# A change to a kernel

A Trainium2 kernel in raw Bass. Each change is traced through the code before it is run; then its result is given, and at the end why.

## The inputs

From the reference program:

~~~python
D_MODEL = 1024
BATCH = 1
SEQ = 128
DEPTH = 2
DEC_BATCH = 1
DEC_SEQ = 256
PAST_LEN = 128
GRID_W = 64
N_EVEN = (DEPTH + 1) // 2
N_ODD = DEPTH // 2
CHUNK = 128
Q_BLOCK = 128
RET_HEADS = 4
RET_DK = 128
RET_DV = 128
ML_HEADS = 4
ML_DK = 128
ML_DV = 128
GQA_HEADS = 8
GQA_KV_HEADS = 2
GQA_HD = 64
DIFF_HEADS = 4
DIFF_DH = 64
ROPE_THETA = 10000.0
PEER_HEADS = 8
N_KEYS = 128
N_EXPERTS = N_KEYS * N_KEYS
PK_DIM = 256
PK_TOPK = 16
PEER_BLOCK = 128
N_MOD = 6
ALPHA = (2 * DEPTH) ** 0.25
BETA = (8 * DEPTH) ** -0.25
LN_EPS = 1e-5
RMS_EPS = 1e-6
EVEN_WIDTHS = (RET_HEADS * RET_DK, RET_HEADS * RET_DK, RET_HEADS * RET_DV, RET_HEADS * RET_DV,
               ML_HEADS * ML_DK, ML_HEADS * ML_DK, ML_HEADS * ML_DV, ML_HEADS * ML_DV, 4 * ML_HEADS)
EVEN_IN = sum(EVEN_WIDTHS)
EVEN_MIX = RET_HEADS * RET_DV + ML_HEADS * ML_DV
ODD_IN = sum(ODD_WIDTHS)
ODD_MIX = GQA_HEADS * GQA_HD + DIFF_HEADS * 2 * DIFF_DH
~~~

The reference program's inputs, by name, type and shape:

~~~text
x_prompt: float32 [1, 128, 1024]
x_sample: float32 [1, 256, 1024]
state_ret: float32 [1, 1, 2, 4, 128, 128]
state_mlstm_C: float32 [1, 1, 2, 4, 128, 128]
state_mlstm_n: float32 [1, 1, 2, 4, 128]
state_mlstm_m: float32 [1, 1, 2, 4]
cache_gqa_k: float32 [1, 1, 128, 2, 64]
cache_gqa_v: float32 [1, 1, 128, 2, 64]
cache_diff_k: float32 [1, 1, 128, 4, 2, 64]
cache_diff_v: float32 [1, 1, 128, 4, 128]
c: float32 [1, 1024]
c_ctx: float32 [1024]
ada_w: float32 [2, 1024, 6144]
ada_b: float32 [2, 6144]
ln_g: float32 [2, 2, 1024]
ln_b: float32 [2, 2, 1024]
even_w_in: float32 [1, 1024, 4112]
even_b_gate: float32 [1, 16]
ret_decay_logit: float32 [1, 2, 4]
ret_gn_g: float32 [1, 512]
ml_gn_g: float32 [1, 512]
even_w_out: float32 [1, 1024, 1024]
odd_w_in: float32 [1, 1024, 2304]
q_norm_g: float32 [1, 64]
k_norm_g: float32 [1, 64]
diff_lambda: float32 [1, 4, 64]
diff_subln_g: float32 [1, 128]
odd_w_out: float32 [1, 1024, 1024]
peer_w_q: float32 [2, 1024, 2048]
peer_sub_keys: float32 [2, 2, 128, 128]
peer_u: float32 [2, 16384, 1024]
peer_v: float32 [2, 16384, 1024]
~~~

## The kernel

This version passes the check below. Parts that the changes do not touch are left out, as marked.

~~~python
from contextlib import ExitStack
import math
import numpy as np
import concourse.bass as bass
from concourse import mybir
from concourse.alu_op_type import AluOpType as ALU
F32 = mybir.dt.float32
F32R = mybir.dt.float32r
BF16 = mybir.dt.bfloat16
F16 = mybir.dt.float16
U32 = mybir.dt.uint32
ACT = mybir.ActivationFunctionType
AX = mybir.AxisListType.X
P = 128
D = 1024
KB = D // P
TT = 3
T = TT * P
DEPTH = 2
N_MOD = 6
H = 4
HW = H * P
GQ_HEADS, KV_HEADS, HD = 8, 2, 64
# ... lines 24 to 27 left out
CH = 512
# ... lines 29 to 40 left out
COND = (0, 1, 1)
C_IDENT, C_IOTA, C_KEEPF, C_KEEPB, C_RELF, C_RELB = (P * n for n in range(6))
# ... lines 43 to 47 left out
class Steps:
    def __init__(self, eng, sem):
        self.eng, self.sem, self.n = eng, sem, 0
    def mark(self, ins):
        self.n += 1
        ins.then_inc(self.sem, 1)
    def wait(self):
        self.eng.wait_ge(self.sem, self.n)
# ... lines 56 to 58 left out
def build(nc, I, O):
# ... lines 60 to 69 left out
    def sb(st, name, shape, dt=F32):
        return st.enter_context(nc.sbuf_tensor(unique(name), shape, dt))
    def ps(st, name, shape, dt=F32):
        return st.enter_context(nc.psum_tensor(unique(name), shape, dt))
    def sem(st, name):
        s = nc.alloc_semaphore(unique(name))
        taken_sems.append(s)
        return s
    with top:
        X = sb(top, "X", [P, TT, D])
        CST = sb(top, "CST", [P, C_ALL])
        MOD = sb(top, "MOD", [P, DEPTH, N_MOD * KB, 2])
        CT = sb(top, "cond_t", [P, KB, 2])
        CTZ = sb(top, "cond_slots", [P, KB, 14])
        B = sb(top, "ada_b_t", [P, DEPTH * N_MOD * KB])
        GATE = sb(top, "GATE", [P, 2, D])
        LNC = sb(top, "ln_cols", [P, 2, DEPTH * 2, KB])
        FOLD = sb(top, "ln_fold", [P, 2, KB, 2])
        ROOM = -(-nc.sbuf_base // 32) * 32
        WD = nc.dram_tensor("spread_gates", [P, TD // TG, N_KEYS, TG], F32).ap()
        ident = CST[:, C_IDENT:C_IDENT + P]
# ... lines 91 to 104 left out
        def part_columns(pe, PM, ROW, PICK, row, part, turned):
            to = PM[:, part * 16:part * 16 + 16].rearrange("p (q c j) -> p c q j", q=4, c=2)
# ... lines 107 to 122 left out
        def even_project(first_ada, HT, HH, HL, W, w_in, QKT, RV, RG, MVA, MO, LI, FF, RT, rows, KR, MHR, MLR):
            DT, QD, KD, CD = RT
# ... lines 125 to 128 left out
            with ExitStack() as st:
# ... lines 130 to 139 left out
                SG = sb(st, "sigmoid", [P, 2, EVEN_CH])
# ... lines 141 to 145 left out
                E = sb(st, "cond_e", [P, KB, 2])
# ... lines 147 to 153 left out
                SU = EX[:, :, :].rearrange("p (d h) e -> p d h e", d=2)
# ... lines 155 to 157 left out
                QF = cols[:, 11 * P:15 * P].rearrange("p (d t l) -> p d t l", d=2, t=2)
# ... lines 159 to 167 left out
                PM = ps(st, "mod_ps", [P, N_MOD * KB * 2])
                PJ = ps(st, "proj_ps", [P, 4, CH])
# ... lines 170 to 185 left out
                    sem(st, n) for n in ("x_turned", "x_taken", "first_mod_made", "ht_made", "h_split"))
                aw_used, row_ready, turned, rows_zero, pick_made, gate_mod, cols_made, gate_rows, gate_taken = (
# ... lines 188 to 228 left out
                def _(pool):
                    pool.memset(GW[:, :, :], 0.0).then_inc(zeroed, 1)
                    pool.memset(GB[:, :], 0.0).then_inc(zeroed, 1)
                    pool.memset(MVA[:, :, :, P:P + 1], 1.0).then_inc(ones_done, 1)
                    pool.wait_ge(zeroed, 2)
                    pool.wait_ge(first_used, FIRST - 1)
                    for kind, at in enumerate((0, 64, 32, 96)):
                        pool.dma_start(GW[:, :, at:at + H], I["even_w_gate"][kind]).then_inc(gate_in, 16)
                        pool.dma_start(GB[at:at + H, :], I["even_b_gate"][kind]).then_inc(gate_in, 16)
                    pool.wait_ge(ones_done, 1)
                    pool.wait_ge(gates_done, 1)
                    pool.memset(M0[:, :], 0.0).then_inc(rows_zeroed, 1)
                    pool.memset(ONE[:, :], 1.0).then_inc(rows_zeroed, 1)
                    pool.memset(MM[:, :], 0.0).then_inc(rows_zeroed, 1)
                    pool.memset(BB[:, :], 0.0).then_inc(rows_zeroed, 1)
                    pool.memset(SM[:, :, :], 0.0).then_inc(rows_zeroed, 1)
                    pool.wait_ge(rows_zeroed, 5)
                    for d in range(2):
                        pool.dma_start(M0[32 * d:32 * d + H, :], I["state_m"][d]).then_inc(m_in, 16)
                    pool.wait_ge(gate_mod, 1)
                    pool.tensor_copy(COLS[:, :, :, :], MOD[:, 0, 2 * KB:3 * KB, :].unsqueeze(3).broadcast_to([P, KB, 2, P])).then_inc(cols_made, 1)
# ... lines 250 to 415 left out
                def _(act):
# ... lines 417 to 429 left out
                    def k_decayed(h):
# ... lines 431 to 435 left out
                        for i, (t, d) in enumerate(KINDS):
                            ins = act.activation(KR[:, i, :], PJ[:, 3, t * P:(t + 1) * P], ACT.Copy, scale=KD[:, d * H + h:d * H + h + 1])
# ... lines 438 to 452 left out
                    for g in range(PAIRS):
                        act.wait_ge(mod_made, g + 1)
                        for kb in (2 * g, 2 * g + 1):
                            act.wait_ge(xt_taken, kb + 1)
                            for c, at in enumerate((slice(0, P), slice(P, T))):
                                ins = act.activation(HT[:, kb, at], HT[:, kb, at], ACT.Identity, scale=MOD[:, 0, KB + kb, c:c + 1],
                                                     bias=MOD[:, 0, kb, c:c + 1])
# ... lines 460 to 473 left out
                    for n in range(NCH):
                        for i in range(items(n + 1) - items(n)):
                            item = items(n) + i
                            act.wait_ge(item_done, item + 1)
                            if n < NT:
                                act.activation(QKT[:, item, :], PJ[:, item % 4, 0:T], ACT.Copy,
                                               scale=P ** -0.5 if item // 4 % 2 else 1.0).then_inc(item_taken, 1)
# ... lines 481 to 546 left out
                def _(dve):
# ... lines 548 to 575 left out
                    def ret_decays(h):
# ... lines 577 to 581 left out
                        for d in range(2):
                            ins = dve.tensor_tensor(QF[:, d, :, :], QKT[:, h, P:T].rearrange("p (t l) -> p t l", t=2),
                                                    QD[:, d * H + h:d * H + h + 1, :].broadcast_to([P, 2, P]), ALU.mult)
                        ins.then_inc(q_dec, 1)
                    def ret_take(h):
# ... lines 587 to 590 left out
                        for d in range(2):
                            ins = dve.scalar_tensor_tensor(SU[:, d, h, :], S0[:, d, h, :], CD[:, d * H + h:d * H + h + 1],
# ... lines 593 to 644 left out
                    dve.tensor_reduce(PICK[:, :], ident.rearrange("p (j c) -> p c j", j=4), AX, ALU.add).then_inc(pick_made, 1)
                    for kb in range(KB):
                        dve.wait_ge(xt_done, kb + 1)
                        dve.tensor_copy(HT[:, kb, :], PJ[:, kb % 4, 0:T]).then_inc(xt_taken, 1)
# ... lines 649 to 653 left out
                    mods, sums = parts(MOD[:, 0, 0:2 * KB, :]), parts(PM[:, 0:4 * KB].rearrange("p (c j) -> p c j", j=2))
                    bias = B[:, 0:2 * KB].rearrange("p (a k) -> p a k", a=2)
                    for g in range(PAIRS):
# ... lines 657 to 661 left out
                        for kb in (2 * g, 2 * g + 1):
                            dve.wait_ge(ht_made, kb + 1)
                            v.seq(dve.tensor_copy(HH[:, kb, :], HT[:, kb, :]))
                            dve.tensor_tensor(HL[:, kb, :], HT[:, kb, :], HH[:, kb, :].bitcast(F32), ALU.subtract).then_inc(h_split, 1)
                        if g == 0:
                            low_part(1)
                    for n in range(NCH):
# ... lines 669 to 698 left out
                        if n == 6:
# ... lines 700 to 703 left out
                            v.wait()
# ... lines 705 to 709 left out
                        if n == 5:
                            dve.wait_ge(turned, 1)
# ... lines 712 to 714 left out
                    dve.wait_ge(turned, REST // 4)
# ... lines 716 to 722 left out
        def norm_apply(act, t, S, root_in, root_out, scaled, normed):
            act.wait_ge(root_in, t + 1)
            act.activation(S[2][:, t, 2:3], S[2][:, t, 2:3], ACT.Sqrt).then_inc(root_out, 1)
            act.wait_ge(scaled, t + 1)
            for half in range(2):
                x = X[:, t, half * CH:(half + 1) * CH]
                act.activation(x, x, ACT.Identity, scale=S[2][:, t, 2:3], bias=S[2][:, t, 3:4]).then_inc(normed, 1)
        def turn_tile(pe, PO, t, normed, turned):
            for half in range(2):
                pe.wait_ge(normed, 2 * t + half + 1)
                for kb in range(4):
                    at = (4 * half + kb) * P
                    mm = pe.transpose(PO[:, t, half, kb * P:(kb + 1) * P], X[:, t, at:at + P], ident)
                mm.then_inc(turned, 1)
        def fold_tile(act, PO, HT, t, turned, taken, halves=1):
            c = COND[t]
            for half in range(halves):
                act.wait_ge(turned, 2 * t + half + 1)
                for kb in range(4):
                    ins = act.activation(HT[:, t, 4 * half + kb, :], PO[:, t, half, kb * P:(kb + 1) * P], ACT.Identity,
                                         scale=FOLD[:, 0, 4 * half + kb, c:c + 1], bias=FOLD[:, 1, 4 * half + kb, c:c + 1])
            ins.then_inc(taken, 1)
        def split_tile(dve, v, PO, HT, HH, HL, t, turned, taken):
            at, c = slice(t * P, (t + 1) * P), COND[t]
            dve.wait_ge(turned, 2 * t + 2)
            for kb in range(4, KB):
                v.mark(dve.tensor_scalar(HT[:, t, kb, :], PO[:, t, 1, (kb - 4) * P:(kb - 3) * P], FOLD[:, 0, kb, c:c + 1],
                                         FOLD[:, 1, kb, c:c + 1], ALU.mult, ALU.add))
            v.wait()
# ... lines 752 to 783 stand in the diff
            to = f if stay else x
            v.seq(dve.tensor_tensor(f, f, GATE[:, COND[t], at], ALU.mult))
            v.seq(dve.scalar_tensor_tensor(to, x, ALPHA, f, ALU.mult, ALU.add))
            v.seq(dve.bn_stats(S[1][:, half, :], to))
        def norm_root(dve, v, t, S, root_in):
            v.seq(dve.bn_aggr(S[2][:, t, 0:2], S[1][:, :, :].rearrange("p a b -> p (a b)")))
            dve.tensor_scalar_add(S[2][:, t, 2:3], S[2][:, t, 1:2], LN_EPS).then_inc(root_in, 1)
        def norm_scale(dve, v, t, S, root_out, scaled):
            dve.wait_ge(root_out, t + 1)
            v.seq(dve.reciprocal(S[2][:, t, 2:3], S[2][:, t, 2:3]))
            dve.tensor_scalar(S[2][:, t, 3:4], S[2][:, t, 0:1], S[2][:, t, 2:3], -1.0, ALU.mult, ALU.mult).then_inc(scaled, 1)
            dve.wait_ge(scaled, t + 1)
        def restore_x(pool, LN, row_in, step, done):
            pool.wait_ge(row_in, 32)
            for t in range(TT):
                pool.tensor_tensor(X[:, t, :], X[:, t, :], LN[:, 0, :], ALU.mult).then_inc(step, 1)
                pool.wait_ge(step, t + 1)
# ... lines 801 to 812 stand in the diff
                ML = nc.alloc_sbuf_tensor_at(unique("mix_lo"), [P, TT, KB, P], F32R, offset=at)[:, :, :, :]
                WHC = sb(st, "w_out_hi", [P, 4, CH], F32R)[:, :, :]
                WL = nc.alloc_sbuf_tensor_at(unique("w_out_lo"), [P, 2, KB, CH], F32R, offset=w_at)[:, :, :, :]
# ... lines 816 to 821 left out
                PF = ps(st, "f_ps", [P, TT, 2, CH])
                normed, x_turned, x_taken, scaled = (sem(st, n) for n in ("normed", "x_turned", "x_taken", "scaled"))
                (row_in, v_step, root_in, root_out, hr_in, hr_out, mix_ready, turned, mix_hi, taken, w_hi, w_lo, ret_first, ret_done, f_done) = (
                    sem(st, n) for n in ("rows_in", "v_step", "root_in", "root_out", "hr_in", "hr_out", "mix_ready", "turned", "mix_hi_ready",
                                         "taken", "w_hi_ready", "w_lo_ready", "ret_first_done", "ret_done", "f_done"))
# ... lines 827 to 833 left out
                def _(sp):
                    load_ahead(sp, ahead)
                    sp.wait_ge(ret_done, 1)
                    load_ahead(sp, behind)
                @block.tensor
                def _(pe):
                    def turn_mix(t):
                        pe.wait_ge(mix_ready, t + 1)
                        if t >= 2:
                            pe.wait_ge(taken, t - 1)
                        for h in range(H):
                            mm = pe.transpose(PT[:, t % 2, h * P:(h + 1) * P], MIX[:, t, h, :], ident)
                        mm.then_inc(turned, 1)
                    def products(t, n, k):
                        if t == 0 and k % 2 == 0:
                            pe.wait_ge(w_lo, PIECES.index((n, k)) + 1)
                        to = slice(t * P, (t + 1) * P)
                        hi, lo = (MHR[:, k, to], MLR[:, t, k, :]) if k < H else (MH[:, k - H, to], ML[:, t, k - H, :])
                        for part, (m, w) in enumerate(((hi, high(n, k)), (hi, WL[:, n, k:k + 1, :]), (lo, high(n, k)))):
                            mm = pe.matmul(PF[:, t, n, :], m, w.rearrange("p a n -> p (a n)"),
                                           start=(k == 0 and part == 0), stop=(k == KB - 1 and part == 2), skip_group_check=True)
                        return mm
                    def first_products():
                        to = slice(0, P)
                        for part, (m, w) in enumerate(((MHR[:, :, to], WH[0, 0]), (MLR[:, 0], WH[0, 0]), (MHR[:, :, to], WL[:, 0]))):
                            for k in range(H):
                                if part == 2 and k % 2 == 0:
                                    pe.wait_ge(w_lo, PIECES.index((0, k)) + 1)
                                pe.matmul(PF[:, 0, 0, :], m[:, k, :], w[:, k, :], start=(k == 0 and part == 0), stop=False, skip_group_check=True)
                    for n in range(2):
                        for t in range(TT):
                            if (n, t) == (0, 0):
                                first_products()
                                continue
                            for k in range(H):
                                mm = products(t, n, k)
# ... lines 870 to 894 stand in the diff
                        n, k = PIECES[p]
                        if (n, k) == (1, 4):
                            act.wait_ge(ret_first, 1)
                        act.activation(high(n, k, 2), W[:, n, k:k + 2, :], ACT.Copy).then_inc(w_hi, 1)
                    def head_root(t):
                        act.wait_ge(hr_in, t + 1)
                        r = HR[:, t * H:(t + 1) * H]
                        act.activation(r, r, ACT.Sqrt).then_inc(hr_out, 1)
                    def mix_high(t):
                        act.wait_ge(turned, t + 1)
# ... lines 905 to 919 left out
                    act.wait_ge(wq_in[0], 16)
                    for b in range(2):
                        act.activation(WQH[:, b], WQ[:, 0, :, b * P:(b + 1) * P], ACT.Copy).then_inc(first_w, 1)
# ... lines 923 to 938 stand in the diff
                    def w_low(p):
                        n, k = PIECES[p]
                        if p >= MADE:
                            dve.wait_ge(w_hi, p - MADE + 1)
                        dve.tensor_tensor(WL[:, n, k:k + 2, :], W[:, n, k:k + 2, :], high(n, k, 2).bitcast(F32), ALU.subtract).then_inc(w_lo, 1)
                    def head_norm(t):
# ... lines 945 to 947 left out
                        v.wait()
                        for h in range(H):
                            v.mark(dve.bn_aggr(HM[:, a + h, :], HS[:, a + h, :]))
                        v.wait()
# ... lines 952 to 954 left out
                        for h in range(H):
                            m = MIX[:, t, h, :]
                            v.mark(dve.tensor_scalar(m, m, HM[:, a + h, 0:1], HR[:, a + h:a + h + 1], ALU.subtract, ALU.mult))
                        v.wait()
                        dve.wait_ge(row_in, 16)
                        m = MIX[:, t, :, :].rearrange("p h e -> p (h e)")
                        dve.tensor_tensor(m, m, GN[:, :], ALU.mult).then_inc(mix_ready, 1)
                    def mix_low(t):
# ... lines 963 to 968 stand in the diff
                    w_low(2)
                    w_low(3)
# ... lines 971 to 974 left out
                    w_low(6)
                    w_low(7)
# ... lines 977 to 1001 stand in the diff
                ML = nc.alloc_sbuf_tensor_at(unique("mix_lo"), [P, TT, KB, P], F32R, offset=at)[:, :, :, :]
                WH = [nc.alloc_sbuf_tensor_at(unique("w_out_hi"), [P, 4, CH], F32R, offset=ROOM + o)[:, :, :] for o in (160256, 168448)]
# ... lines 1004 to 1007 left out
                PF = ps(st, "f_ps", [P, TT, 2, CH])
                normed, x_turned, x_taken, scaled = (sem(st, n) for n in ("normed", "x_turned", "x_taken", "scaled"))
                (v_step, root_in, root_out, turned, mix_hi, taken, w_hi, w_lo, f_done) = (
                    sem(st, n) for n in ("v_step", "root_in", "root_out", "turned", "mix_hi_ready", "taken", "w_hi_ready", "w_lo_ready",
                                         "f_done"))
# ... lines 1013 to 1020 left out
                def _(sp):
                    load_ahead(sp, ahead)
                    sp.wait_ge(turned, 2 * TT)
                    load_ahead(sp, behind)
                @block.tensor
                def _(pe):
                    def turn_mix(n):
                        t, half = divmod(n, 2)
                        if n >= 2:
                            pe.wait_ge(taken, n - 1)
                        for k in range(4):
                            mm = pe.transpose(PT[:, n % 2, k * P:(k + 1) * P], MIX[:, t, 4 * half + k, :], ident)
                        mm.then_inc(turned, 1)
                    def first_products():
                        to = slice(0, P)
# ... lines 1036 to 1040 left out
                        for half in range(2):
# ... lines 1042 to 1044 left out
                            pe.wait_ge(taken, 1)
                            for k in range(2 * half, 2 * half + 2):
                                pe.matmul(PF[:, 0, 0, :], ML[:, 0, k, :], high(0, k).rearrange("p a n -> p (a n)"), start=False, stop=False)
                    def products(t, n, k):
                        if t == 0 and k % 2 == 0:
                            pe.wait_ge(w_lo, (n * KB + k) // 2 + 1)
                        for part, (m, w) in enumerate(((MH[:, k, t * P:(t + 1) * P], high(n, k)), (MH[:, k, t * P:(t + 1) * P], low(n, k)),
                                                       (ML[:, t, k, :], high(n, k)))):
                            mm = pe.matmul(PF[:, t, n, :], m, w.rearrange("p a n -> p (a n)"),
                                           start=(k == 0 and part == 0), stop=(k == KB - 1 and part == 2))
                        return mm
                    turn_mix(0)
                    turn_mix(1)
                    for t in range(TT):
                        for half in range(2):
                            if (t, half) == (0, 0):
                                first_products()
                            else:
                                pe.wait_ge(taken, 2 * t + half + 1)
                                for k in range(4 * half, 4 * half + 4):
                                    mm = products(t, 0, k)
                            if half == 1:
                                mm.then_inc(f_half, 1)
                            if t + 1 < TT:
                                turn_mix(2 * t + 2 + half)
# ... lines 1070 to 1085 stand in the diff
                        n, k = divmod(2 * p, KB)
                        if p == 0:
                            act.wait_ge(w_in, 32)
                        if p == 6:
                            act.wait_ge(f_half, TT)
                        act.activation(high(n, k, 2), W[:, n, k:k + 2, :], ACT.Copy).then_inc(w_hi, 1)
                    def mix_high(n):
                        t, half = divmod(n, 2)
                        act.wait_ge(turned, n + 1)
# ... lines 1095 to 1110 left out
                    act.wait_ge(wq_in[0], 16)
                    for b in range(2):
                        act.activation(WQH[:, b], WQ[:, 0, :, b * P:(b + 1) * P], ACT.Copy).then_inc(first_w, 1)
# ... lines 1114 to 1129 stand in the diff
                    def w_low(p):
                        n, k = divmod(2 * p, KB)
                        dve.wait_ge(w_hi, p + 1)
                        dve.tensor_tensor(low(n, k, 2), W[:, n, k:k + 2, :], high(n, k, 2).bitcast(F32), ALU.subtract).then_inc(w_lo, 1)
                    def mix_low(n):
                        t, half = divmod(n, 2)
# ... lines 1136 to 1141 stand in the diff
                    mix_low(1)
                    w_low(2)
                    w_low(3)
# ... lines 1145 to 1148 left out
                    w_low(5)
                    mix_low(5)
                    w_low(6)
# ... lines 1152 to 1169 stand in the diff
            def at(self, name, offset, shape, dt=F32):
                n = math.prod(shape[1:]) * (2 if dt in (BF16, F16) else 4)
                assert offset % 32 == 0 and offset + n <= self.size, (name, offset, n, self.size)
                return nc.alloc_sbuf_tensor_at(unique(name), shape, dt, offset=self.base + offset)[(slice(None),) * len(shape)]
# ... lines 1174 to 1178 left out
        def hidden_products(pe, PH_, UH, UL, HH, HL, n, uh, ul, g_done, h_done):
# ... lines 1180 to 1184 left out
            for k in range(KB):
                for part, (u, x) in enumerate(((UH, HH), (UH, HL), (UL, HH))):
                    mm = pe.matmul(PH_[:, b, 0:T], u[:, b, k * P:(k + 1) * P], x[:, k, :],
                                   start=(k == 0 and part == 0), stop=(k == KB - 1 and part == 2))
            mm.then_inc(h_done, 1)
        def peer_front(l, M, shared, rows, ada):
            (HH, HL, U, UH, UL, HG, V0, W0, PH_, HD, u_in, uh, ul, h_done, g_done, w0_in, WQ, KEY, wq_in, key_in, hg_out, WQH, PQ) = shared
            PICK0, IDIG, IDXV, IDXG, ACT0 = rows
            with ExitStack() as st:
# ... lines 1194 to 1221 left out
                R = M.at("second_gated", M.phase + 12288, [P, 3, 2, 16, P], F16)
# ... lines 1223 to 1237 left out
                PS = ps(early, "score_ps", [P, CH])
                if ada is not None:
# ... lines 1240 to 1243 left out
                    PM = ps(early, "mod_ps", [P, N_MOD * KB * 2])
# ... lines 1245 to 1298 left out
                def _(pool):
                    restore_x(pool, LN, ln_in, x_step, x_back)
                    if ada is not None:
                        pool.wait_ge(aw_used, PIECES)
                    pool.tensor_copy(COLS[:, :, :, :], MOD[:, l, 5 * KB:6 * KB, :].unsqueeze(3).broadcast_to([P, KB, 2, P])).then_inc(cols_made, 1)
                    pool.wait_ge(cols_made, 1)
# ... lines 1305 to 1509 left out
                def _(dve):
# ... lines 1511 to 1572 left out
                    def key_sums(t, c):
                        ins = dve.tensor_reduce(GS[:, t, 1 + c, :], EQ[:, :, :], AX, ALU.add)
# ... lines 1575 to 1611 left out
                    def one_hots(h):
# ... lines 1613 to 1622 left out
                        for part, g in enumerate((G1, G2)):
                            ins = dve.tensor_tensor(pairs(R[:, h % 3, part]), pairs(R[:, h % 3, 1]), each(g), ALU.mult)
# ... lines 1625 to 1696 left out
        def peer_experts(l, M, shared, rows, out, behind, follow):
            (HH, HL, U, UH, UL, HG, V0, W0, PH_, HD, u_in, uh, ul, h_done, g_done, w0_in, WQ, KEY, wq_in, key_in, hg_out, WQH, PQ) = shared
            PICK0, IDIG, IDXV, IDXG, ACT0 = rows
            with ExitStack() as st:
# ... lines 1701 to 1707 left out
                S = (None, M.at("ln_stats", M.phase + 71616, [P, 2, 6]), M.at("ln_moments", M.phase + 71680, [P, TT, 4]))
# ... lines 1709 to 1716 left out
                HT = M.at("next_ht", M.phase, [P, TT, KB, P])
                if out is None:
                    NHH, NHL, OW, ow_in, OWH, OWL, Z = follow
                    ow_hi, ow_lo, h_hi, h_ready, first_done, first_taken = (sem(st, n) for n in (
                        "odd_w_hi_ready", "odd_w_lo_ready", "next_h_hi", "next_h_ready", "first_odd_done", "first_odd_taken"))
                V, W = (V0, V1), (W0, W1)
                PO = ps(st, "out_ps", [P, TT, 2, CH])
# ... lines 1724 to 1730 left out
                x_ready, x_step, x_last, f_half = sem(st, "x_ready"), sem(st, "x_step"), sem(st, "x_last"), sem(st, "f_half_done")
# ... lines 1732 to 1738 left out
                SET = 2
# ... lines 1740 to 1805 left out
                def _(pe):
# ... lines 1807 to 1814 left out
                    def row_sums(s):
                        groups = range(SET * s, SET * s + SET)
# ... lines 1817 to 2072 left out
        def peer_buffers(l):
            M = Map(ROOM, nc.sbuf_usable_end - ROOM)
# ... lines 2075 to 2077 left out
            HG = M.at("hidden_ring", 0, [P, 2, 4, T])
            HH = M.at("h_hi", 12288, [P, KB, T], F32R)
            HL = M.at("h_lo", 24576, [P, KB, T], F32R)
            U = tuple(M.at(f"u_slot{n}", M.u + 16384 * n, [P, JC, KB * P]) for n in range(2))
            WQ = M.at("peer_wq", M.wq, [P, 2, KB, 256])
            KEY = M.at("keys_t", M.wq + 16384, [P, 2, N_KEYS])
# ... lines 2084 to 2089 left out
            WQH = M.at("wq_hi", M.wq_hi, [P, 2, KB, P], F32R)
            UH = M.at("u_hi", M.u + 32768, [P, 2, KB * P], F32R)
            with ExitStack() as banks:
                PH_ = ps(banks, "hidden_ps", [P, 2, CH])
                PQ = ps(banks, "q_ps", [P, 2, CH])
            return M, HH, HL, U, HG, WQ, KEY, u_in, wq_in, key_in, WQH, UH, PH_, PQ, wq, u, key
        def peer(l, buffers, out=None, behind=(), follow=None):
            with ExitStack() as st:
                M, HH, HL, U, HG, WQ, KEY, u_in, wq_in, key_in, WQH, UH, PH_, PQ = buffers[:14]
# ... lines 2099 to 2102 left out
                HD = nc.dram_tensor(unique("hidden"), [P, N_KEYS // 4, 4, T], F32).ap()
# ... lines 2104 to 2114 left out
        def odd_project(HH, HL, W, w_in, WH, WL, Z, GS, LN, COLS, ctx):
            with ExitStack() as st:
# ... lines 2117 to 2123 left out
                MS = sb(st, "mean_square", [P, TT, NN])
                RO = sb(st, "rotated", [P, 4, ROPE_HEADS, 32])
                assert nc.sbuf_base <= ROOM + ODD_SPLIT
                PJ = ps(st, "proj_ps", [P, 4, CH])
# ... lines 2128 to 2132 left out
                g_in, done, taken, v_step, root_in, root_out, rows_ready, out_st = (
# ... lines 2134 to 2136 left out
                def _(sp):
                    sp.dma_start(LN[:, 0, :], spread(I["ln_g"][0, 1:2, :], D)).then_inc(ln_in, 16)
                    sp.dma_start(LN[:, 1, :], spread(I["ln_b"][0, 1:2, :], D)).then_inc(ln_in, 16)
                    for n in range(READY_LOW + SLOTS, NCH):
                        sp.wait_ge(w_lo, 2 * (n - SLOTS - READY_LOW) + 2)
                        sp.dma_start(W[n % SLOTS], I["odd_w"][n]).then_inc(w_in[n % SLOTS], 16)
                    sp.dma_start(CK[:, 0, :], I["cache_gk"]).then_inc(c_in, 16)
                    for g in range(2):
                        sp.dma_start(CK[:, 1, g * HD:(g + 1) * HD], I["cache_gk"][:, (1 - g) * HD:(2 - g) * HD]).then_inc(c_in, 16)
                    sp.dma_start(CK[:, 2:6, :].rearrange("p b n -> p (b n)"), I["cache_dk"]).then_inc(c_in, 16)
                    sp.dma_start(CV[:, 0:P], I["cache_gv"]).then_inc(c_in, 16)
                    sp.dma_start(CV[:, P:5 * P], I["cache_dv"]).then_inc(c_in, 16)
                    sp.dma_start(LB[:, :], spread(I["diff_lambda"], 4 * HD)).then_inc(l_in, 16)
                    sp.dma_start(SG[:, :], spread(I["diff_subln_g"], P)).then_inc(l_in, 16)
                    sp.wait_ge(rows_ready, 1)
                    sp.wait_ge(taken, TT * (NCH - 1) + 1 - TAKEN)
                    sp.dma_start(O["new_gk"], Z[:, 0, 512:640]).then_inc(out_st, 16)
                    sp.dma_start(O["new_dk"], Z[:, 0, 1152:1664]).then_inc(out_st, 16)
                    sp.dma_start(O["new_gv"], Z[:, 0, 1664:1792]).then_inc(out_st, 16)
                    sp.dma_start(O["new_dv"], Z[:, 0, 1792:2304]).then_inc(out_st, 16)
                    sp.wait_ge(out_st, 64)
                @block.gpsimd
                def _(pool):
                    pool.tensor_copy(COLS[:, :, :, :], MOD[:, 1, 2 * KB:3 * KB, :].unsqueeze(3).broadcast_to([P, KB, 2, P])).then_inc(cols_made, 1)
                    restore_x(pool, LN, ln_in, x_step, x_back)
                    pool.wait_ge(cols_made, 1)
# ... lines 2163 to 2213 left out
                def _(dve):
# ... lines 2215 to 2237 left out
                    def rotate():
                        dve.wait_ge(taken, TT * ROPE_CH - TAKEN)
                        for t in range(TT):
# ... lines 2241 to 2252 left out
                            for g in range(2):
                                ins = dve.tensor_copy(GS[:, t, g * HD:(g + 1) * HD], Z[:, t, 512 + (1 - g) * HD:512 + (2 - g) * HD])
# ... lines 2255 to 2269 left out
        def attend(Z, GS, MIX, ctx, ahead):
            with ExitStack() as st:
# ... lines 2272 to 2274 left out
                E = sb(st, "exp_s", [P, 2, 2, 3 * P])
# ... lines 2276 to 2303 left out
                def _(sp):
                    load_ahead(sp, ahead)
# ... lines 2306 to 2494 left out
                def _(sp):
                    sp.dma_start(C0[:, :, :, :], I["state_mlstm"]).then_inc(s_in, 16)
                    load_ahead(sp, ahead)
                    sp.dma_start(O["new_m"][0], NM[0:H, P - 1:P]).then_inc(out_st, 16)
                    sp.dma_start(O["new_m"][1], NM[32:32 + H, 0:1]).then_inc(out_st, 16)
                    sp.wait_ge(nc_taken, H)
                    sp.dma_start(O["new_mlstm"], NC[:, :, :, :]).then_inc(out_st, 16)
                    sp.wait_ge(out_st, 48)
# ... lines 2503 to 2599 left out
                def _(pool):
                    for n, (t, d) in enumerate(scale_in):
                        pool.wait_ge(q_exp, n + 1)
                        q = QS[:, t - 1, d, :, :]
                        pool.tensor_tensor(q, q, QKT[:, 2 * H:3 * H, t * P:(t + 1) * P], ALU.mult).then_inc(q_ready, 1)
                    for n in range(N):
                        t, h = divmod(n, H)
                        pool.wait_ge(num_taken, n + 1)
                        pool.tensor_tensor(MIX[:, t, h, :], HB[:, n % 4, :], MO[:, t, h * P:(h + 1) * P], ALU.mult).then_inc(mixed, 1)
                    pool.wait_ge(mixed, N)
# ... lines 2610 to 2680 left out
            HT = sb(ev, "HT", [P, KB, T])
# ... lines 2682 to 2713 left out
                HH = sb(pr, "h_hi", [P, KB, T], F32R)
                HL = sb(pr, "h_lo", [P, KB, T], F32R)
# ... lines 2716 to 2730 left out
        next_h = tuple(nc.alloc_sbuf_tensor_at(unique(n), [P, KB, T], F32R, offset=ROOM + o)[:, :, :] for n, o in (("h_hi", 12288), ("h_lo", 24576)))
# ... lines 2732 to 2781 left out
        at = pos[t * P:(t + 1) * P]
# ... lines 2783 to 2842 left out
    I = {n: nc.dram_tensor(f"in_{n}", v.shape, mybir.dt.from_np(v.dtype), kind="ExternalInput").ap()
         for n, v in arrays.items()}
# ... lines 2845 to 2853 left out
~~~

## The check

Each version is built for the chip and then run in the instruction-level simulator with its race detector on. The run must end, and the outputs must be finite and agree with the reference within bounds. A version can fail by a data race, a semaphore race, a deadlock, NaN or inf, wrong values, a read of memory that it has not written, or a refusal by the build. The simulator fills memory that was never written with NaN and refuses most reads of bytes that still belong to an earlier tile. The race detector takes semaphore waits and drains, with what follows from them, as order. Queue order serves between TensorE's matmuls and transposes, except in the row-tile case below; on another engine it does not order a compute instruction's write after an earlier compute instruction's read, whatever the distance. It also counts as data races, when nothing orders them, two engines on one PSUM bank and 32-partition quadrant, reads included; two matmuls from different row tiles of one tiling mode into one bank and quadrant; and two Pool instructions in which different Q7 cores both read or both write the same 16 partitions, the cores being counted from each operand's start partition. A wait on an engine's compute instruction covers its earlier compute instructions. Most reads of SBUF or PSUM bytes last written under another tensor's name are refused, padding included.

## Change 1, to the kernel above

~~~diff
--- before.py
+++ after.py
@@ -752,32 +752,13 @@
             dve.wait_ge(taken, t + 1)
             v.seq(dve.tensor_copy(HH[:, :, at], HT[:, t, :, :]))
             v.seq(dve.tensor_tensor(HL[:, :, at], HT[:, t, :, :], HH[:, :, at].bitcast(F32), ALU.subtract))
-        def high_tile(act, HT, HH, t, taken, h_hi):
-            act.wait_ge(taken, t + 1)
-            act.activation(HH[:, :, t * P:(t + 1) * P], HT[:, t, :, :], ACT.Copy).then_inc(h_hi, 1)
-        def low_tile(dve, HT, HH, HL, t, h_hi, h_lo):
-            at = slice(t * P, (t + 1) * P)
-            dve.wait_ge(h_hi, t + 1)
-            dve.tensor_tensor(HL[:, :, at], HT[:, t, :, :], HH[:, :, at].bitcast(F32), ALU.subtract).then_inc(h_lo, 1)
         def front_groups(PQ, PH_, WQH, UH):
             return ([(PQ[:, b, :], WQH[:, b]) for b in range(2)]
                     + [(PH_[:, b, :], UH[:, b, :].rearrange("p (k n) -> p k n", k=KB)) for b in range(2)])
-        def first_parts(pe, to, w, h):
-            for k in range(KB):
-                pe.matmul(to[:, 0:T], w[:, k, :], h[:, k, :], start=(k == 0), stop=False, skip_group_check=True)
         def last_parts(pe, to, w, h, last):
             for k in range(KB):
                 mm = pe.matmul(to[:, 0:T], w[:, k, :], h[:, k, :], start=False, stop=(last and k == KB - 1), skip_group_check=True)
             return mm
-        def fold_high_tile(dve, v, PO, HT, HH, t, turned, taken, h_hi):
-            at, c = slice(t * P, (t + 1) * P), COND[t]
-            dve.wait_ge(turned, 2 * t + 2)
-            for kb in range(4, KB):
-                v.mark(dve.tensor_scalar(HT[:, t, kb, :], PO[:, t, 1, (kb - 4) * P:(kb - 3) * P], FOLD[:, 0, kb, c:c + 1],
-                                         FOLD[:, 1, kb, c:c + 1], ALU.mult, ALU.add))
-            v.wait()
-            dve.wait_ge(taken, t + 1)
-            dve.tensor_copy(HH[:, :, at], HT[:, t, :, :]).then_inc(h_hi, 1)
         def norm_half(dve, v, f, t, half, S, stay=False):
             at = slice(half * CH, (half + 1) * CH)
             x = X[:, t, at]
@@ -801,12 +782,80 @@
                 pool.tensor_tensor(X[:, t, :], X[:, t, :], LN[:, 1, :], ALU.add).then_inc(done, 1)
             pool.wait_ge(done, TT)
         def norm_tiles(st):
-            return (sb(st, "ln_tmp", [P, D]), sb(st, "ln_stats", [P, 2, 6]), sb(st, "ln_moments", [P, TT, 4]))
+            return (sb(st, "ln_tmp", [P, D]), sb(st, "ln_stats", [P, TT, 2, 6]), sb(st, "ln_moments", [P, TT, 4]))
+        def of_tile(S, t):
+            return (S[0], S[1][:, t], S[2])
+        HALF_KB = KB // 2
+        def fold_half(eng, PO, to, t, half):
+            c = COND[t]
+            for i in range(HALF_KB):
+                kb = HALF_KB * half + i
+                x, scale, bias = PO[:, t, half, i * P:(i + 1) * P], FOLD[:, 0, kb, c:c + 1], FOLD[:, 1, kb, c:c + 1]
+                if half == 0:
+                    ins = eng.activation(to[:, kb, :], x, ACT.Identity, scale=scale, bias=bias)
+                else:
+                    ins = eng.tensor_scalar(to[:, kb, :], x, scale, bias, ALU.mult, ALU.add)
+            return ins
+        def tail_act(act, PF, HT, HH, S, root_in, root_out, scaled, normed, x_turned, x_taken, half_taken, h_hi_rest):
+            norm_apply(act, 0, S, root_in, root_out, scaled, normed)
+            fold_tile(act, PF, HT, 0, x_turned, x_taken, 2)
+            norm_apply(act, 1, S, root_in, root_out, scaled, normed)
+            act.wait_ge(x_turned, 3)
+            fold_half(act, PF, HT[:, 1], 1, 0).then_inc(x_taken, 1)
+            act.wait_ge(x_taken, 2)
+            act.activation(HH[:, 0:HALF_KB, P:2 * P], HT[:, 1, 0:HALF_KB, :], ACT.Copy).then_inc(h_hi_rest, 1)
+            act.wait_ge(root_in, TT)
+            act.activation(S[2][:, 2, 2:3], S[2][:, 2, 2:3], ACT.Sqrt).then_inc(root_out, 1)
+            act.wait_ge(scaled, TT)
+            x = X[:, 2, 0:CH]
+            act.activation(x, x, ACT.Identity, scale=S[2][:, 2, 2:3], bias=S[2][:, 2, 3:4]).then_inc(normed, 1)
+            act.wait_ge(x_turned, 5)
+            fold_half(act, PF, HH[:, :, 2 * P:T], 2, 0).then_inc(h_hi_rest, 1)
+            act.wait_ge(half_taken, 1)
+            act.activation(HH[:, HALF_KB:KB, P:2 * P], HT[:, 1, HALF_KB:KB, :], ACT.Copy).then_inc(h_hi_rest, 1)
+            fold_half(act, PF, HT[:, 2], 2, 0).then_inc(x_taken, 1)
+            act.wait_ge(x_taken, 3)
+        def tail_low(pool, HT, HH, HL, h_hi, h_hi_rest, h_lo):
+            for t, ready, n in ((0, h_hi, 1), (1, h_hi_rest, 4)):
+                at = slice(t * P, (t + 1) * P)
+                pool.wait_ge(ready, n)
+                pool.tensor_tensor(HL[:, :, at], HT[:, t, :, :], HH[:, :, at].bitcast(F32), ALU.subtract).then_inc(h_lo, 1)
+            pool.wait_ge(h_lo, 2)
+        def tail_high(dve, HT, HH, x_taken, h_hi):
+            dve.wait_ge(x_taken, 1)
+            dve.tensor_copy(HH[:, :, 0:P], HT[:, 0, :, :]).then_inc(h_hi, 1)
+        def tail_dve(dve, v, PF, HT, HH, HL, S, root_in, root_out, scaled, x_turned, x_taken, half_taken, h_hi_rest, h_lo):
+            norm_root(dve, v, 2, of_tile(S, 2), root_in)
+            norm_scale(dve, v, 2, S, root_out, scaled)
+            x = X[:, 2, CH:D]
+            dve.tensor_scalar(x, x, S[2][:, 2, 2:3], S[2][:, 2, 3:4], ALU.mult, ALU.add).then_inc(scaled, 1)
+            dve.wait_ge(x_turned, 4)
+            fold_half(dve, PF, HT[:, 1], 1, 1).then_inc(half_taken, 1)
+            dve.wait_ge(x_turned, 6)
+            fold_half(dve, PF, HH[:, :, 2 * P:T], 2, 1).then_inc(h_hi_rest, 1)
+            fold_half(dve, PF, HT[:, 2], 2, 1).then_inc(half_taken, 1)
+            dve.wait_ge(x_taken, 3)
+            dve.wait_ge(half_taken, 2)
+            dve.wait_ge(h_hi_rest, 4)
+            dve.tensor_tensor(HL[:, :, 2 * P:T], HT[:, 2, :, :], HH[:, :, 2 * P:T].bitcast(F32), ALU.subtract).then_inc(h_lo, 1)
+            dve.wait_ge(h_lo, TT)
+        def tail_turn(pe, PF, normed, scaled, x_turned):
+            for half in range(2):
+                pe.wait_ge(*((scaled, TT + 1) if half else (normed, 5)))
+                for kb in range(HALF_KB):
+                    at = (HALF_KB * half + kb) * P
+                    mm = pe.transpose(PF[:, 2, half, kb * P:(kb + 1) * P], X[:, 2, at:at + P], ident)
+                mm.then_inc(x_turned, 1)
+        def tail_products(pe, groups, HH, tiles):
+            at = slice(tiles[0] * P, (tiles[-1] + 1) * P)
+            for to, w in groups:
+                for k in range(KB):
+                    pe.matmul(to[:, at], w[:, k, :], HH[:, k, at], start=(tiles[0] == 0 and k == 0), stop=False, skip_group_check=True)
         def out_project_even(MIX, MH, MHR, MLR, WHA, WHB, W, w_at, l, HH, HL, ahead, behind, follow):
             WQ, wq_in, WQH, U, u_in, UH, PH_, PQ = follow
             with ExitStack() as st:
-                first_w, h_hi, h_hi_last, h_lo, f_half = (
-                    sem(st, n) for n in ("first_w_ready", "h_hi_ready", "h_hi_last_ready", "h_lo_ready", "f_half_done"))
+                first_w, h_hi, h_hi_rest, h_lo, f_half, half_taken = (
+                    sem(st, n) for n in ("first_w_ready", "h_hi_ready", "h_hi_rest_ready", "h_lo_ready", "f_half_done", "half_taken"))
                 S = norm_tiles(st)
                 at = -(-nc.sbuf_base // 32) * 32
                 HT = sb(st, "next_ht", [P, TT, KB, P])
@@ -870,25 +919,23 @@
                             if (n, t) in ((1, 0), (1, 2)):
                                 turn_mix(t // 2)
                         mm.then_inc((ret_first, ret_done)[n], 1)
-                    for t in range(TT):
+                    for t, n in ((0, 0), (0, 1), (1, 0), (2, 0), (1, 1), (2, 1)):
                         pe.wait_ge(taken, t + 1)
-                        for n in range(2):
-                            for k in range(H, KB):
-                                mm = products(t, n, k)
-                                if t == TT - 1 and n == 0 and k == H + 1:
-                                    turn_tile(pe, PF, 0, normed, x_turned)
-                            if n == 0:
-                                mm.then_inc(f_half, 1)
-                        mm.then_inc(f_done, 1)
-                        if t == 0:
+                        for k in range(H, KB):
+                            mm = products(t, n, k)
+                            if (t, n, k) == (TT - 1, 1, H):
+                                turn_tile(pe, PF, 0, normed, x_turned)
+                        mm.then_inc((f_half, f_done)[n], 1)
+                        if (t, n) == (0, 1):
                             turn_mix(2)
-                    for t in range(1, TT):
-                        turn_tile(pe, PF, t, normed, x_turned)
+                    turn_tile(pe, PF, 1, normed, x_turned)
+                    groups = front_groups(PQ, PH_, WQH, UH)
                     pe.wait_ge(first_w, 4)
-                    pe.wait_ge(h_hi, 2)
-                    pe.wait_ge(h_hi_last, 1)
-                    for to, w in front_groups(PQ, PH_, WQH, UH):
-                        first_parts(pe, to, w, HH)
+                    pe.wait_ge(h_hi, 1)
+                    tail_products(pe, groups, HH, (0,))
+                    tail_turn(pe, PF, normed, scaled, x_turned)
+                    pe.wait_ge(h_hi_rest, 4)
+                    tail_products(pe, groups, HH, (1, 2))
                 @block.scalar
                 def _(act):
                     def w_high(p):
@@ -923,16 +970,11 @@
                     act.wait_ge(u_in[0], 16)
                     for b in range(2):
                         act.activation(UH[:, b, :], U[0][:, b, :], ACT.Copy).then_inc(first_w, 1)
-                    norm_apply(act, 0, S, root_in, root_out, scaled, normed)
-                    fold_tile(act, PF, HT, 0, x_turned, x_taken, 2)
-                    norm_apply(act, 1, S, root_in, root_out, scaled, normed)
-                    high_tile(act, HT, HH, 0, x_taken, h_hi)
-                    fold_tile(act, PF, HT, 1, x_turned, x_taken, 2)
-                    norm_apply(act, 2, S, root_in, root_out, scaled, normed)
-                    high_tile(act, HT, HH, 1, x_taken, h_hi)
-                    fold_tile(act, PF, HT, 2, x_turned, x_taken)
-                    act.wait_ge(h_hi, 2)
+                    tail_act(act, PF, HT, HH, S, root_in, root_out, scaled, normed, x_turned, x_taken, half_taken, h_hi_rest)
                     act.wait_ge(first_w, 4)
+                @block.gpsimd
+                def _(pool):
+                    tail_low(pool, HT, HH, HL, h_hi, h_hi_rest, h_lo)
                 @block.vector
                 def _(dve):
                     v = Steps(dve, v_step)
@@ -963,6 +1005,12 @@
                         dve.wait_ge(mix_hi, t + 1)
                         dve.tensor_tensor(ML[:, t, 0:H, :], PT[:, t % 2, :].rearrange("p (k l) -> p k l", k=H),
                                           MH[:, :, t * P:(t + 1) * P].bitcast(F32), ALU.subtract).then_inc(taken, 1)
+                    def sums(t, half):
+                        dve.wait_ge((f_half, f_done)[half], t + 1)
+                        norm_half(dve, v, PF[:, t, half, :], t, half, of_tile(S, t))
+                    def norm(t):
+                        norm_root(dve, v, t, of_tile(S, t), root_in)
+                        norm_scale(dve, v, t, S, root_out, scaled)
                     w_low(0)
                     w_low(1)
                     head_norm(0)
@@ -977,25 +1025,22 @@
                     head_norm(2)
                     mix_low(1)
                     fold_norm(dve, v, l, 3, 2 * l)
+                    sums(0, 0)
                     mix_low(2)
-                    for t in range(TT):
-                        for half in range(2):
-                            dve.wait_ge((f_half, f_done)[half], t + 1)
-                            norm_half(dve, v, PF[:, t, half, :], t, half, S)
-                        norm_root(dve, v, t, S, root_in)
-                        norm_scale(dve, v, t, S, root_out, scaled)
-                    low_tile(dve, HT, HH, HL, 0, h_hi, h_lo)
-                    fold_high_tile(dve, v, PF, HT, HH, TT - 1, x_turned, x_taken, h_hi_last)
-                    low_tile(dve, HT, HH, HL, 1, h_hi, h_lo)
-                    at = slice((TT - 1) * P, TT * P)
-                    dve.wait_ge(h_hi_last, 1)
-                    dve.tensor_tensor(HL[:, :, at], HT[:, TT - 1, :, :], HH[:, :, at].bitcast(F32), ALU.subtract).then_inc(h_lo, 1)
-                    dve.wait_ge(h_lo, TT)
+                    sums(0, 1)
+                    norm(0)
+                    sums(1, 0)
+                    sums(2, 0)
+                    sums(1, 1)
+                    norm(1)
+                    tail_high(dve, HT, HH, x_taken, h_hi)
+                    sums(2, 1)
+                    tail_dve(dve, v, PF, HT, HH, HL, S, root_in, root_out, scaled, x_turned, x_taken, half_taken, h_hi_rest, h_lo)
         def out_project_split(MIX, MH, W, w_at, w_in, l, HH, HL, ahead, behind, follow):
             WQ, wq_in, WQH, U, u_in, UH, PH_, PQ = follow
             with ExitStack() as st:
-                first_w, h_hi, h_hi_last, h_lo, f_half = (
-                    sem(st, n) for n in ("first_w_ready", "h_hi_ready", "h_hi_last_ready", "h_lo_ready", "f_half_done"))
+                first_w, h_hi, h_hi_rest, h_lo, f_half, half_taken = (
+                    sem(st, n) for n in ("first_w_ready", "h_hi_ready", "h_hi_rest_ready", "h_lo_ready", "f_half_done", "half_taken"))
                 S = norm_tiles(st)
                 at = -(-nc.sbuf_base // 32) * 32
                 HT = sb(st, "next_ht", [P, TT, KB, P])
@@ -1070,16 +1115,17 @@
                     for t in range(TT):
                         for k in range(KB):
                             mm = products(t, 1, k)
-                            if t == TT - 1 and k == 3:
+                            if t == TT - 1 and k == 0:
                                 turn_tile(pe, PF, 0, normed, x_turned)
                         mm.then_inc(f_done, 1)
-                    for t in range(1, TT):
-                        turn_tile(pe, PF, t, normed, x_turned)
+                    turn_tile(pe, PF, 1, normed, x_turned)
+                    groups = front_groups(PQ, PH_, WQH, UH)
                     pe.wait_ge(first_w, 4)
-                    pe.wait_ge(h_hi, 2)
-                    pe.wait_ge(h_hi_last, 1)
-                    for to, w in front_groups(PQ, PH_, WQH, UH):
-                        first_parts(pe, to, w, HH)
+                    pe.wait_ge(h_hi, 1)
+                    tail_products(pe, groups, HH, (0,))
+                    tail_turn(pe, PF, normed, scaled, x_turned)
+                    pe.wait_ge(h_hi_rest, 4)
+                    tail_products(pe, groups, HH, (1, 2))
                 @block.scalar
                 def _(act):
                     def w_high(p):
@@ -1114,16 +1160,11 @@
                     act.wait_ge(u_in[0], 16)
                     for b in range(2):
                         act.activation(UH[:, b, :], U[0][:, b, :], ACT.Copy).then_inc(first_w, 1)
-                    norm_apply(act, 0, S, root_in, root_out, scaled, normed)
-                    fold_tile(act, PF, HT, 0, x_turned, x_taken, 2)
-                    norm_apply(act, 1, S, root_in, root_out, scaled, normed)
-                    high_tile(act, HT, HH, 0, x_taken, h_hi)
-                    fold_tile(act, PF, HT, 1, x_turned, x_taken, 2)
-                    norm_apply(act, 2, S, root_in, root_out, scaled, normed)
-                    high_tile(act, HT, HH, 1, x_taken, h_hi)
-                    fold_tile(act, PF, HT, 2, x_turned, x_taken)
-                    act.wait_ge(h_hi, 2)
+                    tail_act(act, PF, HT, HH, S, root_in, root_out, scaled, normed, x_turned, x_taken, half_taken, h_hi_rest)
                     act.wait_ge(first_w, 4)
+                @block.gpsimd
+                def _(pool):
+                    tail_low(pool, HT, HH, HL, h_hi, h_hi_rest, h_lo)
                 @block.vector
                 def _(dve):
                     v = Steps(dve, v_step)
@@ -1136,6 +1177,12 @@
                         dve.wait_ge(mix_hi, n + 1)
                         dve.tensor_tensor(ML[:, t, 4 * half:4 * half + 4, :], PT[:, n % 2, :].rearrange("p (k l) -> p k l", k=4),
                                           MH[:, 4 * half:4 * half + 4, t * P:(t + 1) * P].bitcast(F32), ALU.subtract).then_inc(taken, 1)
+                    def sums(t, half):
+                        dve.wait_ge((f_half, f_done)[half], t + 1)
+                        norm_half(dve, v, PF[:, t, half, :], t, half, of_tile(S, t))
+                    def norm(t):
+                        norm_root(dve, v, t, of_tile(S, t), root_in)
+                        norm_scale(dve, v, t, S, root_out, scaled)
                     w_low(0)
                     mix_low(0)
                     w_low(1)
@@ -1152,18 +1199,13 @@
                     w_low(7)
                     fold_norm(dve, v, l, 3, 2 * l)
                     for t in range(TT):
-                        for half in range(2):
-                            dve.wait_ge((f_half, f_done)[half], t + 1)
-                            norm_half(dve, v, PF[:, t, half, :], t, half, S)
-                        norm_root(dve, v, t, S, root_in)
-                        norm_scale(dve, v, t, S, root_out, scaled)
-                    low_tile(dve, HT, HH, HL, 0, h_hi, h_lo)
-                    fold_high_tile(dve, v, PF, HT, HH, TT - 1, x_turned, x_taken, h_hi_last)
-                    low_tile(dve, HT, HH, HL, 1, h_hi, h_lo)
-                    at = slice((TT - 1) * P, TT * P)
-                    dve.wait_ge(h_hi_last, 1)
-                    dve.tensor_tensor(HL[:, :, at], HT[:, TT - 1, :, :], HH[:, :, at].bitcast(F32), ALU.subtract).then_inc(h_lo, 1)
-                    dve.wait_ge(h_lo, TT)
+                        sums(t, 0)
+                    for t in range(TT - 1):
+                        sums(t, 1)
+                        norm(t)
+                    tail_high(dve, HT, HH, x_taken, h_hi)
+                    sums(2, 1)
+                    tail_dve(dve, v, PF, HT, HH, HL, S, root_in, root_out, scaled, x_turned, x_taken, half_taken, h_hi_rest, h_lo)
         class Map:
             def __init__(self, base, size):
                 self.base, self.size = base, size
~~~

### Trace

1. Hunks in order.
- Helpers `high_tile`, `low_tile`, `first_parts`, `fold_high_tile` go.
- `ln_stats` grows to `[P, TT, 2, 6]`. `of_tile`, `fold_half` and the `tail_*` helpers arrive, touching X, HT, HH, HL, PF, PQ and PH_.
- Semaphores: `h_hi_last` becomes `h_hi_rest`, and `half_taken` is new.
- Even PE loop: order (0,0),(0,1),(1,0),(2,0),(1,1),(2,1), with tile 0 turned at (2,1,4). `tail_products` runs for tile 0, then for tiles 1 and 2.
- Even ACT calls `tail_act`, and a Pool block calls `tail_low`.
- Even DVE uses `sums`/`norm` with `sums(0, 0)` before `mix_low(2)`.
- The split version gets the same tail; its turn moves from k == 3 to k == 0.

2. Does the new even product order meet its waits? `f_half` rises after (0,0), (1,0), (2,0) to 1, 2, 3, and `f_done` after (0,1), (1,1), (2,1). `sums(t, half)` waits for t+1 on the matching one, so each value means its own tile. `pe.wait_ge(taken, t + 1)` asks 1, 1, 2, 3, 2, 3. `mix_low(2)` supplies 3; it needs `turn_mix(2)`, issued after (0,1), before any wait for 3. `sums(0, 0)` needs only `f_half` 1, which follows `taken` 1. No cycle arises.

3. Can the tail deadlock? ACT goes from `norm_apply(0)` to `fold_tile(0)`, which needs `x_turned` 2. PE turns tile 0 inside (2,1) on `normed` 1 and 2. DVE `norm(1)` needs `root_out` 2, which follows that fold. Then `tail_high` needs `x_taken` 1, already due. PE turns tile 1 on `normed` 3 and 4, and takes `first_w` 4 and `h_hi` 1. DVE does `sums(2, 1)` on `f_done` 3, `root_in` 3, ACT Sqrt, `scaled` 3, then `scaled` 4. ACT gives `normed` 5, PE turns both halves, and `x_turned` reaches 6. ACT's `half_taken` 1 comes from DVE after `x_turned` 4. Everything ends.

4. Is X tile 2 ready for the transposes? Half 0 is written by ACT (`normed` 5), half 1 by the DVE `tensor_scalar` (`scaled` 4). Its scalars come from `norm_scale`, which ends with `dve.wait_ge(scaled, t + 1)`. These waits also cover earlier DVE use of PF[:,2,0] and PF[:,2,1], so the transposes may overwrite both banks.

5. Are the fold reads in separate banks? ACT reads PF[:,1,0] and PF[:,2,0]; DVE reads PF[:,1,1] and PF[:,2,1]. Each half of 512 fp32 is one 2 KiB bank, so two engines never share one here.

6. Do PQ and PH_ overwrite PF too early? They are four banks made in a released stack, so they alias banks of this phase; PT's allocation is left out. With PT's two banks first and PF's six after, PH_ meets PT and PQ meets PF tile 0. PF tile 0 is last read by `fold_tile(0)`, giving `x_taken` 1, `tail_high`, `h_hi` 1, then PE. That chain holds for this layout. Unseen lines could give another.

7. Are the accumulation flags right? For each bank, tile 0 with k = 0 starts, columns 0:128. The Trainium skill's PSUM page says that start clears the bits across the whole bank. Columns 128:384 then overwrite at k = 0 with start=False and add for k = 1..7. The intervening transposes go to PF tile 2, in other banks of that layout. Correct.

8. Does HT clash with ML at the same offset? Tile t of each is 4096 bytes at the same place. HT tile 0 is written after `x_turned` 1, behind products (0,0) and (0,1) on PE. Tiles 1 and 2 follow `x_turned` 3 and beyond, behind all products. Ordered.

9. Is HH complete at `h_hi_rest` 4? The increments are ACT tile 1 low half, ACT tile 2 low half, ACT tile 1 high half, and DVE tile 2 high half. There are exactly four in total, and every wait on it asks for 4, so which engine comes first is immaterial. HT tile 1 for Pool is complete through `x_taken` 2 and `half_taken` 1, both upstream of ACT's copies. DVE's final subtraction waits on `x_taken` 3, `half_taken` 2 and `h_hi_rest` 4, covering HT and HH tile 2.

10. Who increments `h_lo`? Pool does so after tile 0 and after tile 1, then executes `pool.wait_ge(h_lo, 2)`. DVE also increments it after tile 2, then waits for TT = 3. Previously all three increments were DVE's. Can DVE's come before Pool's second? Pool's tile 1 instruction is gated by `pool.wait_ge(ready, 4)` on `h_hi_rest`. DVE's tile 2 instruction is gated by `x_taken` 3, `half_taken` 2 and the same `h_hi_rest` 4. Neither waits for the other. With `h_lo` = 1 after Pool tile 0, value 2 can be reached by Pool tile 1 or by DVE tile 2.

11. Could something upstream of Pool's wait force one set? Pool issues its wait after its tile 1 instruction, but issue is not completion; that is why the wait exists. Nothing on DVE waits for `h_lo` before its increment, and nothing on Pool waits for DVE's tile 2 increment. So the wait for 2 can be met by {Pool 0, Pool 1} or by {Pool 0, DVE 2}. In the second case Pool passes its wait with tile 1's HL write still open. The DVE wait for 3 takes all three and is sound.

12. The other shared counters: `scaled` and `half_taken` are DVE only, `x_taken` and `normed` ACT only, `x_turned` PE only, `h_hi` one DVE increment. None repeats this pattern.

13. Remaining items. Pool writes HL tile 0 after `h_hi` 1, possibly while PE still runs (2,1), where DVE formerly wrote it after `f_done` 3. Whether HL overlaps MH or the weights depends on left-out allocations. The stats tile goes from 48 to 144 bytes per partition, small. Pool's operands are SBUF, legal. Callers of the removed helpers in unseen lines cannot be judged.

14. Weighing: dataflow, banks and liveness close on the printed lines. The one printed violation is `pool.wait_ge(h_lo, 2)` on a counter that DVE raises independently, in both projections. An HL overlap would be met earlier but is only possible. The forecast is a semaphore race on `h_lo`.

Verdict before the run: it fails with a semaphore race (chance of passing: 10 in 100).

### Result

The version failed with a semaphore race.

~~~text
SemaphoreRace: Pool (I-3357) waits for semaphore $108 h_lo_ready_1 >= 2, which can be met by Pool (I-3172) (incremented it to 1), Pool (I-3174) (incremented it to 2) and also by Pool (I-3172) (incremented it to 1), DVE (I-3352) (incremented it to 3): on hardware the wait may pass after either.
~~~

## Trying a fix

Steps 10 and 11 found it: I-3357 is `pool.wait_ge(h_lo, 2)` in `tail_low`; I-3172 and I-3174 are Pool's subtractions, and I-3352 is DVE's, whose increment needs no Pool increment. Counting all `TT` increments in that helper mends both projections.

~~~diff
--- before.py
+++ after.py
@@ -821,5 +821,5 @@
                 pool.wait_ge(ready, n)
                 pool.tensor_tensor(HL[:, :, at], HT[:, t, :, :], HH[:, :, at].bitcast(F32), ALU.subtract).then_inc(h_lo, 1)
-            pool.wait_ge(h_lo, 2)
+            pool.wait_ge(h_lo, TT)
         def tail_high(dve, HT, HH, x_taken, h_hi):
             dve.wait_ge(x_taken, 1)
~~~

Exactly three increments exist per `h_lo`, so a wait for `TT` = 3 leaves none uncounted. DVE's third increment never waits for Pool's final wait, so no cycle appears, and no space is added. The remaining risk is a fault the first one hid: Pool now writes HL tile 0 while products of (2,1) may still run, and left-out allocations decide whether those bytes overlap. That possibility weighs less than the closed race. Chance of passing: 82 in 100.

The patched version passed the check.

The run confirms that counting all three increments closes the race in both projections, and it shows no hidden fault; the patched version was not run on a chip. The patch cures the fault and keeps the whole change. It gives up a little freedom at the end of Pool's block, which now also stays open until DVE's tile 2 subtraction has finished. The possible overlap under HL named in the forecast did not appear.

## Why change 1 failed

The case turns on a rule of the tools: an increment that a wait for at least a count did not count is safe when it is ordered after the wait, or after the increments that the wait counted. DVE's increment was ordered after neither. Before the change one engine made all three increments, and the printed wait on them asked for the full total, so none was left uncounted.

On a chip the wait could pass with tile 1's HL write open, but in the printed code the DVE wait for 3 still covers that write before DVE leaves. Whether a later phase relied on Pool's own wait depends on how the blocks join, which is not printed; harm is unclear.

The trace in hindsight. The forecast was right, and steps 10 and 11 decided it: "value 2 can be reached by Pool tile 1 or by DVE tile 2".

The bank layout in step 6 and the HL overlap in step 13 rested on left-out allocations. The patched version keeps those accesses and passed, so the check found no fault there.

To carry over. When increments of one semaphore are split between two engines, check every wait below the full total: it must not be reachable with the other engine's increment in place of the intended one.
